# A change to a kernel

A Trainium2 kernel in raw Bass. Each change is traced through the code before it is run; then its result is given, and at the end why.

## The inputs

From the reference program:

~~~python
D_MODEL = 1024
BATCH = 1
SEQ = 128
DEPTH = 1
DEC_BATCH = 1
DEC_SEQ = 512
PAST_LEN = 256
GRID_W = 64
D_MIX = D_MODEL
D_RWKV = D_MIX // 2
D_CONV = D_MIX - D_RWKV
HEAD_DIM = 64
N_RWKV_HEADS = D_RWKV // HEAD_DIM
CONV_WIDTH = 31
LORA_W = 64
LORA_A = 64
LORA_G = 128
N_GROUPS = 4
N_EXP_PER_GROUP = 8
N_EXPERTS = N_GROUPS * N_EXP_PER_GROUP
TOP_K = 2
D_EXPERT = 256
N_MOD = 6
RMS_EPS = 1e-6
LN_EPS = 1e-5
GN_EPS = 64e-5
SHIFT_COLS = 3 * D_RWKV + LORA_W + LORA_A
IN_COLS = SHIFT_COLS + LORA_G + 2 * D_CONV
kernel_name = 'hymba_rwkv7_conformer_hmoe_diffusion_step'
~~~

The reference program's inputs, by name, type and shape:

~~~text
x_prompt: float32 [1, 128, 1024]
x_sample: float32 [1, 512, 1024]
state_rwkv: float32 [1, 1, 2, 8, 64, 64]
c: float32 [1, 1024]
c_ctx: float32 [1024]
ada_w: float32 [1, 1024, 6144]
ada_b: float32 [1, 6144]
norm1_g: float32 [1, 1024]
w_in: float32 [1, 1024, 2816]
tshift_mu: float32 [1, 2, 1664]
decay_w0: float32 [1, 2, 512]
decay_lora_b: float32 [1, 2, 64, 512]
iclr_a0: float32 [1, 2, 512]
iclr_lora_b: float32 [1, 2, 64, 512]
key_k: float32 [1, 2, 512]
key_a: float32 [1, 2, 512]
bonus_r_k: float32 [1, 2, 8, 64]
gate_lora_b: float32 [1, 128, 512]
gn_g: float32 [1, 512]
gn_b: float32 [1, 512]
conv_dw_w: float32 [1, 31, 512]
conv_dw_b: float32 [1, 512]
conv_ln_g: float32 [1, 512]
conv_ln_b: float32 [1, 512]
w_out: float32 [1, 1024, 1024]
norm2_g: float32 [1, 1024]
router_group_w: float32 [1, 1024, 4]
router_group_b: float32 [1, 4]
router_expert_w: float32 [1, 1024, 32]
router_expert_b: float32 [1, 32]
expert_w_gate: float32 [1, 32, 1024, 256]
expert_w_up: float32 [1, 32, 1024, 256]
expert_w_down: float32 [1, 32, 256, 1024]
final_norm_g: float32 [1024]
~~~

## The kernel

This version passes the check below. Parts that the changes do not touch are left out, as marked.

~~~python
from contextlib import ExitStack
import concourse.bass as bass
from concourse import mybir
F32 = mybir.dt.float32
I32 = mybir.dt.int32
U32 = mybir.dt.uint32
ALU = mybir.AluOpType
ACT = mybir.ActivationFunctionType
AX_X = mybir.AxisListType.X
P = 128
D = 1024
KD = D // P
TP, TS = 128, 512
T = TP + TS
TILES = T // P
# ... lines 16 to 22 left out
NEXP, NGRP, EPG, DE = 32, 4, 8, 256
# ... lines 24 to 29 left out
CT = T + 15
# ... lines 31 to 46 left out
class Chain:
    def __init__(self, eng, sem):
        self.eng, self.sem, self.n = eng, sem, 0
    def __call__(self, ins):
        self.n += 1
        ins.then_inc(self.sem, 1)
        self.eng.wait_ge(self.sem, self.n)
    def announce(self, ins, sem, n):
        ins.then_inc(sem, 1)
        self.eng.wait_ge(sem, n)
def build(nc, ins, consts, pos, outs):
    ctx = ExitStack()
    with ctx:
        def sem(name):
            return ctx.enter_context(nc.semaphore(name))
# ... lines 62 to 64 left out
        arena = ctx.enter_context(nc.sbuf_tensor("arena", [P, ARENA], F32))
        psum = [ctx.enter_context(nc.psum_tensor(f"bank{i}", [P, 512], F32)) for i in range(8)]
        def view(off, *shape):
            n = 1
            for s in shape:
                n *= s
            v = arena[:, off:off + n]
            if len(shape) == 2:
                v = v.rearrange("p (a b) -> p a b", b=shape[1])
            if len(shape) == 3:
                v = v.rearrange("p (a b c) -> p a b c", b=shape[1], c=shape[2])
            return v
# ... lines 77 to 79 left out
            def take(self, *shape):
                n = 1
                for s in shape:
                    n *= s
                off = self.at
                self.at += n
                assert self.at <= self.end, (self.at, self.end)
                return view(off, *shape)
# ... lines 88 to 95 left out
        def const(name):
            return cst[:, COFF[name]:COFF[name] + dict(CONSTS)[name]]
        ident, headones, ones = const("ident"), const("headones"), const("ones")
# ... lines 99 to 139 left out
        NADA, NWIN = 3, 5
# ... lines 141 to 150 left out
        regt = Region(wbase, wbase + 2 * D)
        adab, modblk = regt.take(2, 512), regt.take(2, 512)
        condP = view(set1_end, KD, 32)
        regh = Region(set1_at, set1_end)
        hT = regh.take(KD, T)
        wring = regh.take(NWIN, KD, P)
# ... lines 157 to 166 stand in the diff
        d_self, a_self, g_self = sem("vector_step"), sem("scalar_step"), sem("pool_step")
        s_silu, s_gst = sem("cond_silu_done"), sem("gate_sigmoids_stored")
        s_rowsT = sem("rows_transposed")
# ... lines 170 to 192 left out
        def ada_load(m):
            sp = nc.sync
            if m >= NADA:
                sp.wait_ge(s_adamm, m - NADA + 1)
            sp.dma_start(adaw[:, m % NADA], ins["ada_w"][m]).then_inc(s_adaw[m % NADA], 16)
            if m >= 4:
# ... lines 199 to 202 left out
                sp.dma_start(adab[0:2, m % 2],
                             ins["ada_b"][0:1, m * 512:(m + 1) * 512].broadcast_to([2, 512])).then_inc(s_adab[m % 2], 16)
# ... lines 205 to 207 left out
        def sp_front():
            sp = nc.sync
            sp.dma_start(cst, consts).then_inc(s_const, 16)
            sp.dma_start(crow[0:8, :], ins["c_ctx"].rearrange("(k p) -> k p", p=P)).then_inc(s_rows, 16)
            sp.dma_start(crow[8:16, :], ins["c"][0].rearrange("(k p) -> k p", p=P)).then_inc(s_rows, 16)
# ... lines 213 to 239 left out
        def z_taken_by_scalar(chain, n):
# ... lines 241 to 243 left out
            if kind == "ca":
                act.wait_ge(s_zeva, n)
                act.sem_inc(s_zeva, 1)
                return
            act.wait_ge(s_zmm, n + 1)
            if kind == "gate":
                chain(nc.scalar.activation(gbuf[:, 0:HALF], lo[:, 0:HALF], ACT.Sigmoid))
                nc.scalar.activation(gbuf[:, HALF:T], hi[:, 0:HALF], ACT.Sigmoid).then_inc(s_zeva, 1)
# ... lines 252 to 264 left out
            nc.scalar.activation(dst[:, ZS:ZS + HALF - TP], lo[:, TP:HALF], ACT.Copy).then_inc(s_zeva, 1)
        def act_front():
# ... lines 267 to 286 left out
            act.dma_start(lorab[0:64], ins["decay_lora_b"][0].rearrange("o l c -> l o c")).then_inc(s_lora, 16)
            act.dma_start(lorab[64:128], ins["iclr_lora_b"][0].rearrange("o l c -> l o c")).then_inc(s_lora, 16)
            act.wait_ge(s_rows, ROWS_ALL)
            nc.scalar.activation(crow[0:16, :], crow[0:16, :], ACT.Silu).then_inc(s_silu, 1)
# ... lines 291 to 309 left out
            for k in range(4):
                for c, cols in enumerate((slice(0, P), slice(P, T))):
                    ins_ = nc.scalar.activation(hT[:, k, cols], hT[:, k, cols], ACT.Identity,
                                                bias=modcol[:, 0, 2 * k + c:2 * k + c + 1],
                                                scale=modcol[:, 1, 2 * k + c:2 * k + c + 1])
# ... lines 315 to 320 left out
        def mod_block(chain, m):
            dve, i = nc.vector, m - 4
            dve.wait_ge(s_modT, m + 1)
            dve.wait_ge(s_adab[m % 2], 16 * (i // 2 + 1))
# ... lines 325 to 328 left out
        def z_taken_by_vector(chain, n):
# ... lines 330 to 332 left out
            if kind in ("gate", "cb"):
                dve.sem_inc(s_zevd, 1)
# ... lines 335 to 409 left out
        def ada_block(m):
            pe = nc.tensor
            pe.wait_ge(s_adaw[m % NADA], 16 * (m // NADA + 1))
# ... lines 413 to 446 left out
        def pe_front():
# ... lines 448 to 453 left out
            nc.tensor.transpose(psum[3][:, at:at + 16], crow[0:16, :], ident[0:16, 0:16]).then_inc(s_rowsT, 1)
# ... lines 455 to 487 left out
        def current(z, seg):
            d, _, off, n, _ = seg
            return z[:, off:off + n][:, ::-1] if d else z[:, off:off + n]
        def previous(z, seg):
            d, _, off, n, _ = seg
# ... lines 493 to 575 left out
        for _ev, _u, _ in order("pe"):
# ... lines 577 to 604 left out
        def sp_mix():
            sp = nc.sync
            for ev, u, i in order("sp"):
# ... lines 608 to 642 left out
                elif ev == "final":
# ... lines 644 to 646 left out
                    sp.dma_start(gateb, ins["gate_lora_b"][0]).then_inc(s_gateb, 16)
# ... lines 648 to 657 left out
        def act_mix(chain):
            act = nc.scalar
            for ev, u, i in order("act"):
# ... lines 661 to 666 left out
                if ev == "xl":
                    act.wait_ge(s_zeva, ZDONE[12])
                    act.wait_ge(s_zevd, ZDONE[12])
                    for d in range(2):
                        for n, (off, ln, at) in enumerate([(ZP, TP, 0), (ZS, TS, TP)]):
                            seg = (d, 0, off, ln, 0)
                            c = PAR["mu"] + 13 * d + 12
                            chain.announce(nc.scalar.activation(xlora[:, d, at:at + ln], previous(zlora, seg), ACT.Copy,
                                                                scale=par[:, c:c + 1]), s_xlA, 2 * d + n + 1)
# ... lines 676 to 681 left out
                if ev in ("shift_r", "shift_k", "shift_v"):
# ... lines 683 to 687 left out
                    X = (XR, XK, VP[:, C:])[m]
# ... lines 689 to 711 left out
                elif ev == "square":
                    act.wait_ge(s_shiftD, 3 * u + 2)
                    for n, s in enumerate(segs):
                        ins_ = nc.scalar.activation(T0[:, s[4]:s[4] + s[3]], XK[:, s[4]:s[4] + s[3]], ACT.Square,
                                                    scale=pcol("kk", s[0], s[1]))
# ... lines 717 to 778 left out
        def dve_mix(chain):
# ... lines 780 to 784 left out
            for ev, u, i in order("dve"):
# ... lines 786 to 822 left out
                elif ev in ("shift_r", "shift_k", "shift_v"):
                    m = ("shift_r", "shift_k", "shift_v").index(ev)
                    X = (XR, XK, VP[:, C:])[m]
# ... lines 826 to 1011 left out
        def pe_mix():
            pe = nc.tensor
            for ev, u, i in order("pe"):
# ... lines 1015 to 1157 left out
                elif ev == "final":
                    pe.wait_ge(s_ST, step_at(u, 1) + u + 2)
                    for a in range(8):
                        mm = nc.tensor.transpose(psum[6 + a // 4][0:64, (a % 4) * P:(a % 4 + 1) * P],
                                                 ST[:, 0, a, :], ident)
                    mm.then_inc(s_fin, 1)
        EXPERT = 3 * 2048
        NB = 5
# ... lines 1166 to 1178 stand in the diff
        rstd = regs.take(CT)
        g1b, gain2, sh2b = regs.take(2, D), regs.take(2, D), regs.take(2, D)
        h2 = regs.take(D)
        xtmp, xsq, sq_pos = regs.take(D), regs.take(D), regs.take(D)
        rw_, rw_e, rb = regs.take(KD, 4), regs.take(KD, 32), regs.take(36)
        h2T = view(zbase + 3 * PAIRS * ZT + ZT, KD, P)
        routing = Region(ebuf[NB - 1], ebuf[NB - 1] + 4 * CT + 3 * CT)
        h2d = dram("tokens_for_experts", [T, D])
        slots = dram("slots", [NSLOT * P, 4], I32)
        yexp = dram("expert_rows", [2 * T, D])
# ... lines 1189 to 1203 left out
        def sp_out():
# ... lines 1205 to 1212 left out
            sp.dma_start(rw_, ins["router_group_w"][0].rearrange("(k p) n -> p k n", p=P)).then_inc(s_rw, 16)
            sp.dma_start(rw_e, ins["router_expert_w"][0].rearrange("(k p) n -> p k n", p=P)).then_inc(s_rw, 16)
            sp.dma_start(rb[:, 0:4], ins["router_group_b"].broadcast_to([P, 4])).then_inc(s_rw, 16)
            sp.dma_start(rb[:, 4:36], ins["router_expert_b"].broadcast_to([P, 32])).then_inc(s_rw, 16)
            for i in range(TILES):
                sp.dma_start(x2[:, i], tok_src(i)).then_inc(s_x2in, 16)
            for c in range(2):
                for dst, m in ((g1b, 2), (sh2b, 3), (gain2, 4)):
# ... lines 1221 to 1241 stand in the diff
            pe.wait_ge(s_finc, 1)
            for j in range(PAIRS + 1):
                if j < PAIRS:
# ... lines 1245 to 1392 left out
        def act_out(chain):
# ... lines 1394 to 1416 left out
            for j in range(4):
                act.wait_ge(s_cn, j + 1)
                g, b_ = PAR["clg"] + j, PAR["clb"] + j
                chain.announce(nc.scalar.activation(conv[:, j], conv[:, j], ACT.Silu, bias=par[:, b_:b_ + 1],
                                                  scale=par[:, g:g + 1]), s_mixc, j + 1)
            for i in range(TILES):
# ... lines 1423 to 1432 left out
                act.dma_start(h2d[i * P:(i + 1) * P, :], h2).then_inc(s_h2st, 16)
# ... lines 1434 to 1438 left out
        oh = routing.take(2, TILES, 32)
        ohg = routing.take(TILES, 4)
        sel, seq_ = routing.take(TILES, 32), routing.take(TILES, 32)
        both, base = routing.take(TILES, 32), routing.take(TILES + 1, 32)
        pick = routing.take(2, TILES, 32)
        iot = routing.take(32)
        mx, mn = routing.take(2, TILES), routing.take(2, TILES)
# ... lines 1446 to 1452 stand in the diff
        ent = routing.take(NLANE, 4)
        sloti = routing.take(NLANE)
        initt = routing.take(NSLOT, 4)
        MISS = 1 << 20
        NG = 4
# ... lines 1458 to 1474 stand in the diff
            "slot_blank_ready", "slots_blank", "slots_filled", "slots_read", "overflow_list_ready"))
        s_gat = [sem(f"expert_rows_gathered{b}") for b in range(NG)]
        s_escat = [sem(f"expert_out_scattered{b}") for b in range(2)]
        s_fst = [sem(f"final_stored{b}") for b in range(NF)]
        s_et, s_eTa, s_eTd = (sem(n) for n in (
            "expert_rows_turned", "xeT_low_ready", "xeT_high_ready"))
        s_gu, s_silu2, s_hid, s_ht, s_hT, s_edown, s_eoa, s_eod = (sem(n) for n in (
# ... lines 1482 to 1485 left out
        s_ovgo = sem("overflow_dma_may_start")
        s_fg, s_xf, s_fout = sem("final_gains_landed"), sem("final_sum_ready"), sem("final_ready")
        from concourse.bass import IndirectOffsetOnAxis as At
        def dve_route(chain):
            dve = nc.vector
            B5 = [P, TILES, 32]
            iotam = const("expiota")
# ... lines 1493 to 1531 left out
            tot = psum[3][:, 0:160].rearrange("p (i e) -> p i e", e=32)
            for i in range(TILES):
                chain(nc.vector.tensor_tensor(base[:, i + 1], base[:, i], tot[:, i], ALU.add))
# ... lines 1535 to 1564 stand in the diff
            for k in range(2):
                chain(nc.vector.tensor_copy(e2[:, k * TILES:(k + 1) * TILES, 0], tok))
                ins_ = nc.vector.tensor_scalar(e2[:, k * TILES:(k + 1) * TILES, 1], tok, float(k * T), None, ALU.add)
# ... lines 1568 to 1573 stand in the diff
            chain(nc.vector.tensor_tensor(ovc, inc.unsqueeze(1).broadcast_to(so), m_, ALU.is_gt))
            chain(nc.vector.tensor_tensor(ova, ova, ovc, ALU.mult))
# ... lines 1576 to 1584 stand in the diff
            act.wait_ge(s_mx, 1)
            chain.announce(nc.scalar.activation(gexp, gexp, ACT.Exp), s_ge, 1)
            act.wait_ge(s_mx, 2)
# ... lines 1588 to 1592 left out
            nc.tensor.matmul(psum[2][:, 0:160], const("before"), flat, start=True, stop=True)
            nc.tensor.matmul(psum[3][:, 0:160], ones, flat, start=True, stop=True).then_inc(s_rank, 1)
        def pool_route(chain):
            pool = nc.gpsimd
            pool.wait_ge(s_tinit0, 1)
            pool.dma_start(slots.rearrange("(p a) b -> p a b", p=P), initt.bitcast(I32)).then_inc(s_tinit, 16)
# ... lines 1599 to 1603 left out
            for n in range(NLANE):
                pool.indirect_dma_start(out=slots, out_offset=At(ap=sloti[:, n:n + 1].bitcast(U32), axis=0),
                                        in_=ent[:, n, :].bitcast(I32), in_offset=None).then_inc(s_scat, 16)
        def act_table():
            act = nc.scalar
            act.wait_ge(s_scat, 16 * NLANE)
            act.dma_start(tab.bitcast(I32), slots.rearrange("(p a) b -> p a b", p=P)).then_inc(s_tab, 16)
        def gather(pool, n):
# ... lines 1612 to 1759 stand in the diff
                pe.wait_ge(s_gat[n % NG], 16 * (n // NG + 1))
                if n:
                    pe.wait_ge(s_eTa, n)
                    pe.wait_ge(s_eTd, n)
                for c in range(KD):
                    mm = nc.tensor.transpose(psum[c // 4][:, (c % 4) * P:(c % 4 + 1) * P], xe[:, n % NG, c::KD], ident)
                mm.then_inc(s_et, 1)
# ... lines 1767 to 1780 stand in the diff
            def down(n):
                pe.wait_ge(s_hid, n + 1)
                if n:
                    pe.wait_ge(s_hT, n)
                for c in range(2):
                    mm = nc.tensor.transpose(psum[4][:, c * P:(c + 1) * P], hid[:, n % 2, c::2], ident)
                mm.then_inc(s_ht, 1)
                pe.wait_ge(s_hT, n + 1)
# ... lines 1789 to 1809 stand in the diff
            act = nc.scalar
            def turned(n):
                act.wait_ge(s_et, n + 1)
                if n >= 2:
                    act.wait_ge(s_gu, n - 1)
                chain.announce(nc.scalar.activation(xeT[:, n % 2, 0:4], psum[0][:, :].rearrange("p (k t) -> p k t", t=P),
                                                  ACT.Copy), s_eTa, n + 1)
            def out(n):
                act.wait_ge(s_edown, n + 1)
# ... lines 1819 to 1831 stand in the diff
            dve = nc.vector
            def turned(n):
                dve.wait_ge(s_et, n + 1)
                if n >= 2:
                    dve.wait_ge(s_gu, n - 1)
                chain.announce(nc.vector.tensor_copy(xeT[:, n % 2, 4:8], psum[1][:, :].rearrange("p (k t) -> p k t", t=P)),
                             s_eTd, n + 1)
            def out(n):
# ... lines 1840 to 1857 stand in the diff
            return outs["y_prompt"][0] if i == 0 else outs["y_sample"][0, (i - 1) * P:i * P, :]
        def sp_end():
            sp = nc.sync
            for c in range(2):
                sp.dma_start(g2b[:, c], modrows[c:c + 1, 5 * D:6 * D].broadcast_to([P, D])).then_inc(s_fg, 16)
            sp.dma_start(fgain, ins["final_norm_g"].rearrange("(o n) -> o n", o=1).broadcast_to([P, D])
                         ).then_inc(s_fg, 16)
            for i in range(TILES):
                if i >= NF:
                    sp.wait_ge(s_fst[i % NF], 16 * (i // NF))
                for k, dst in enumerate((ya, yb)):
                    sp.dma_start(dst[:, i % NF], yexp[k * T + i * P:k * T + (i + 1) * P, :]).then_inc(s_fin_in[i % NF], 16)
# ... lines 1870 to 1907 left out
        @block.sync
        def _(sp):
# ... lines 1910 to 1920 stand in the diff
            for n in range(4, NEXP):
                experts_load(n)
# ... lines 1923 to 1925 left out
        def _(act):
# ... lines 1927 to 1935 left out
        def _(dve):
# ... lines 1937 to 1944 left out
        def _(pool):
# ... lines 1946 to 1953 left out
        def _(pe):
# ... lines 1955 to 1960 left out
def _constants():
# ... lines 1962 to 1973 left out
    c["ovi"] = np.tile(np.arange(24), (P, 1))
# ... lines 1975 to 2010 left out
~~~

## The check

Each version is built for the chip and then run in the instruction-level simulator with its race detector on. The run must end, and the outputs must be finite and agree with the reference within bounds. A version can fail by a data race, a semaphore race, a deadlock, NaN or inf, wrong values, a read of memory that it has not written, or a refusal by the build. The simulator fills memory that was never written with NaN and refuses most reads of bytes that still belong to an earlier tile. The race detector takes semaphore waits and drains, with what follows from them, as order. Queue order serves between TensorE's matmuls and transposes, except in the row-tile case below; on another engine it does not order a compute instruction's write after an earlier compute instruction's read, whatever the distance. It also counts as data races, when nothing orders them, two engines on one PSUM bank and 32-partition quadrant, reads included; two matmuls from different row tiles of one tiling mode into one bank and quadrant; and two Pool instructions in which different Q7 cores both read or both write the same 16 partitions, the cores being counted from each operand's start partition. A wait on an engine's compute instruction covers its earlier compute instructions. Most reads of SBUF or PSUM bytes last written under another tensor's name are refused, padding included.

## Change 1, to the kernel above

~~~diff
--- before.py
+++ after.py
@@ -157,10 +157,9 @@
         modrows = dram("modrows", [2, 6 * D])
         gsigd = dram("gate_sigmoids", [P, T])
         s_const, s_rows, s_lora = sem("constants_landed"), sem("rows_landed"), sem("lora_landed")
-        s_adaw = s_gtab = [sem(f"ada_block_or_gather_table_landed{b}") for b in range(NADA)]
-        s_adab = s_ptab = [sem(f"ada_bias_or_scatter_table_landed{b}") for b in range(2)]
+        s_adaw = [sem(f"ada_block_landed{b}") for b in range(NADA)]
+        s_adab = [sem(f"ada_bias_landed{b}") for b in range(2)]
         s_win = s_egu = [sem(f"w_in_or_gate_up_landed{b}") for b in range(NWIN)]
-        GTAB_FROM, PTAB_FROM = 4 * 16, 4 * 16
         EGU_FROM = [16 * len(range(b, 22, NWIN)) for b in range(NWIN)]
         s_xt = [sem(f"tokens_landed{b}") for b in range(TILES)]
         s_modst = [sem(f"mod_block_stored{b}") for b in range(2)]
@@ -1166,13 +1165,25 @@
         ebuf = [ARENA - (n + 1) * EXPERT for n in range(NB)]
         regp = Region(wbase, ebuf[NB - 1])
         x2 = regp.take(TILES, D)
-        NPAIR = NEXP // 2
         CAP = P // 2
+        NHOT = 6
+        NPAIR = (NEXP - NHOT) // 2
+        NTILE = NHOT + 1 + NPAIR
+        SECOND = NHOT + NPAIR
+        ROWS = [(0, (0,)), (1, (0,))]
+        for m in range(NPAIR):
+            ROWS.append((NHOT + 1 + m, (NHOT + m, SECOND + m)))
+            if m % 2 and m // 2 < NHOT - 1:
+                ROWS.append((m // 2 + 2, (m // 2 + 1,)))
+        LOADS = []
+        for _tile, _ranks in ROWS:
+            LOADS += [k for k in _ranks if k not in LOADS]
+        LAST_USE = {k: n for n, (_tile, _ranks) in enumerate(ROWS) for k in _ranks}
         NOV = 20
-        NSLOT = NPAIR + NOV
-        OVER = [CAP + P * c for c in range(5)]
+        NSLOT = NTILE + NOV
         tab = regp.take(NSLOT, 4)
         ovid = regp.take(24)
+        eid = regp.take(32)
         regs = Region(ebuf[NB - 1], ebuf[1])
         conv = regs.take(4, CT)
         sq2 = regs.take(2, CT)
@@ -1221,21 +1232,20 @@
                     sp.dma_start(dst[:, c], modrows[c:c + 1, m * D:(m + 1) * D].broadcast_to([P, D])
                                  ).then_inc(s_modb, 16)
             sp.dma_start(h2, ins["norm2_g"].broadcast_to([P, D])).then_inc(s_modb, 16)
-        def expert_of(i):
-            return i // 2 + NPAIR * (i % 2)
         def experts_load(i):
             sp = nc.sync
             b = ebuf[i % NB]
-            done = (i - NB) // 2 + 1
+            e = sp.value_load(eid[0:1, LOADS[i]:LOADS[i] + 1].bitcast(I32), min_val=0, max_val=NEXP - 1)
             for m, name in enumerate(("expert_w_gate", "expert_w_up", "expert_w_down")):
                 if i >= NB:
+                    done = LAST_USE[LOADS[i - NB]] + 1
                     if m == 0:
                         sp.wait_ge(s_gu, done)
                     if m == 2:
                         sp.wait_ge(s_edown, done)
                 landed = s_edw[i % NB] if m == 2 else s_egu[i % NB]
-                sp.dma_start(view(b + 2048 * m, 2048), ins[name][0, expert_of(i)].rearrange("(p c) f -> p (c f)", p=P)
-                             ).then_inc(landed, 16)
+                sp.dma_start(view(b + 2048 * m, 2048), ins[name][0, bass.ds(e, 1)].rearrange(
+                    "o (p c) f -> p (o c f)", p=P)).then_inc(landed, 16)
         def pe_out():
             pe = nc.tensor
             pe.wait_ge(s_YS, step_at(NU - 1, 2))
@@ -1446,7 +1456,10 @@
         gexp = routing.take(TILES, 4)
         t1, t2, t3, t4 = (routing.take(TILES) for _ in range(4))
         r_, ob, kk_, big, tl = (routing.take(2, TILES) for _ in range(5))
+        aa, cap0, dd, isov, row0 = (routing.take(2, TILES) for _ in range(5))
         nt, inc, ovb = routing.take(32), routing.take(32), routing.take(32)
+        key, rank, at_, ce, t32 = (routing.take(32) for _ in range(5))
+        cmp_ = routing.take(32, 32)
         ova, ovc = routing.take(NOV, 32), routing.take(NOV, 32)
         oint = routing.take(24)
         ovn = routing.take(12)
@@ -1458,17 +1471,20 @@
         regm = Region(zbase, wbase)
         xe, xeT = regm.take(NG, D), regm.take(2, KD, P)
         hid, hidT = regm.take(2, 256), regm.take(2, 2, P)
-        eo = regm.take(2, D)
-        gtab, stab, ptab = regm.take(2, 4), regm.take(2, 4), regm.take(2, 4)
-        OVBUF = [ebuf[2], ebuf[3]]
+        eo = regm.take(3, D)
+        rtab = regm.take(4)
+        OVB = NEXP % NB
+        OVSTEP = 8
         rege = Region(zbase, wbase)
         NF = 3
         ya, yb = rege.take(NF, D), rege.take(NF, D)
         g2b, fgain, fsq = rege.take(2, D), rege.take(D), rege.take(D)
         s_edw = [sem(f"expert_down_landed{b}") for b in range(NB)]
-        s_stab = [sem(f"overflow_scale_table_landed{b}") for b in range(2)]
-        OV_LOADS = [len(range(2 + s, NEXP, NB)) for s in range(2)]
-        OV_GATHERS = NPAIR // NG
+        s_rtab = sem("round_table_landed")
+        s_ids = sem("experts_by_rank_ready")
+        OV_LOADS = len(range(OVB, NEXP, NB))
+        OV_GATHERS = len(range(0, NTILE, NG))
+        OV_SCATTERS = len(range(0, NTILE - 2, 2))
         s_mx, s_ge, s_oh, s_rank, s_ent = (sem(n) for n in (
             "gate_logits_centred", "gate_exponentials", "experts_picked", "ranks_summed", "slot_entries_ready"))
         s_tinit0, s_tinit, s_scat, s_tab, s_ovst = (sem(n) for n in (
@@ -1535,30 +1551,45 @@
             chain(nc.vector.tensor_tensor(both, psum[2][:, 0:160].rearrange("p (i e) -> p i e", e=32),
                                           base[:, 0:TILES], ALU.add))
             n_e = base[:, TILES]
-            chain(nc.vector.tensor_scalar(nt, n_e, float(OVER[0]), None, ALU.is_gt))
-            for c in OVER[1:]:
-                chain(nc.vector.scalar_tensor_tensor(nt, n_e, float(c), nt, ALU.is_gt, ALU.add))
+            w3 = [P, 32, 32]
+            chain(nc.vector.scalar_tensor_tensor(key, n_e, 32.0, iotam, ALU.mult, ALU.subtract))
+            chain(nc.vector.tensor_tensor(cmp_, key.unsqueeze(1).broadcast_to(w3), key.unsqueeze(2).broadcast_to(w3),
+                                          ALU.is_gt))
+            chain(nc.vector.tensor_reduce(rank, cmp_, AX_X, ALU.add))
+            chain(nc.vector.tensor_scalar(t32, rank, float(SECOND), float(CAP * NSLOT - NPAIR), ALU.is_ge, ALU.mult))
+            chain(nc.vector.scalar_tensor_tensor(at_, rank, 1.0, rank, ALU.is_ge, ALU.add))
+            chain(nc.vector.tensor_tensor(at_, at_, t32, ALU.add))
+            chain(nc.vector.tensor_scalar(ce, rank, float(NHOT), float(P - CAP), ALU.is_lt, ALU.mult))
+            chain(nc.vector.tensor_scalar(t32, rank, 1.0, float(P), ALU.is_lt, ALU.mult))
+            chain(nc.vector.scalar_tensor_tensor(ce, ce, float(CAP), t32, ALU.add, ALU.add))
+            chain(nc.vector.tensor_tensor(t32, n_e, ce, ALU.subtract))
+            chain(nc.vector.tensor_scalar(nt, t32, 0.0, None, ALU.is_gt))
+            for c in range(1, 5):
+                chain(nc.vector.scalar_tensor_tensor(nt, t32, float(P * c), nt, ALU.is_gt, ALU.add))
             chain(nc.vector.tensor_tensor_scan(inc, const("ones")[:, 0:32], nt, 0.0, ALU.mult, ALU.add))
             chain(nc.vector.tensor_tensor(ovb, inc, nt, ALU.subtract))
             four = [P, 2, TILES, 32]
             chain(nc.vector.tensor_tensor(pick, oh, both.unsqueeze(1).broadcast_to(four), ALU.mult))
             chain(nc.vector.tensor_reduce(r_, pick, AX_X, ALU.add))
-            chain(nc.vector.tensor_tensor(pick, oh, ovb.unsqueeze(1).unsqueeze(1).broadcast_to(four), ALU.mult))
-            chain(nc.vector.tensor_reduce(ob, pick, AX_X, ALU.add))
-            chain(nc.vector.tensor_scalar(kk_, r_, float(OVER[0]), None, ALU.is_ge))
-            for c in OVER[1:]:
-                chain(nc.vector.scalar_tensor_tensor(kk_, r_, float(c), kk_, ALU.is_ge, ALU.add))
-            chain(nc.vector.tensor_scalar(mn, mn, 64.0, None, ALU.add))
-            chain(nc.vector.tensor_scalar(big, mn, float(NPAIR), float(CAP * NSLOT - NPAIR), ALU.is_ge, ALU.mult))
-            chain(nc.vector.tensor_tensor(mn, mn, big, ALU.add))
-            chain(nc.vector.tensor_scalar(big, kk_, 1.0, None, ALU.min))
-            chain(nc.vector.tensor_tensor(tl, ob, kk_, ALU.add))
-            chain(nc.vector.scalar_tensor_tensor(tl, tl, float(NPAIR - 1 + (P - CAP) * NSLOT), mn,
-                                                 ALU.add, ALU.subtract))
-            chain(nc.vector.tensor_tensor(tl, tl, big, ALU.mult))
-            chain(nc.vector.tensor_tensor(tl, tl, mn, ALU.add))
-            chain(nc.vector.scalar_tensor_tensor(tl, r_, float(NSLOT), tl, ALU.mult, ALU.add))
-            chain(nc.vector.scalar_tensor_tensor(tl, kk_, float(-P * NSLOT), tl, ALU.mult, ALU.add))
+            for per_expert, per_row in ((at_, aa), (ovb, ob)):
+                chain(nc.vector.tensor_tensor(pick, oh, per_expert.unsqueeze(1).unsqueeze(1).broadcast_to(four), ALU.mult))
+                chain(nc.vector.tensor_reduce(per_row, pick, AX_X, ALU.add))
+            chain(nc.vector.tensor_scalar(big, aa, float(NHOT + 1), float(P - CAP), ALU.is_lt, ALU.mult))
+            chain(nc.vector.tensor_scalar(cap0, aa, 1.0, float(P), ALU.is_lt, ALU.mult))
+            chain(nc.vector.scalar_tensor_tensor(big, big, float(CAP), cap0, ALU.add, ALU.add))
+            chain(nc.vector.tensor_tensor(dd, r_, big, ALU.subtract))
+            chain(nc.vector.tensor_scalar(isov, dd, 0.0, None, ALU.is_ge))
+            chain(nc.vector.tensor_scalar(kk_, dd, float(P), None, ALU.is_ge))
+            for c in range(2, 5):
+                chain(nc.vector.scalar_tensor_tensor(kk_, dd, float(P * c), kk_, ALU.is_ge, ALU.add))
+            chain(nc.vector.scalar_tensor_tensor(cap0, r_, float(P), cap0, ALU.is_ge, ALU.mult))
+            chain(nc.vector.scalar_tensor_tensor(row0, r_, float(NSLOT), aa, ALU.mult, ALU.add))
+            chain(nc.vector.scalar_tensor_tensor(row0, cap0, (1.0 - P * NSLOT) / P, row0, ALU.mult, ALU.add))
+            chain(nc.vector.scalar_tensor_tensor(tl, dd, float(NSLOT), ob, ALU.mult, ALU.add))
+            chain(nc.vector.scalar_tensor_tensor(tl, kk_, 1.0 - P * NSLOT, tl, ALU.mult, ALU.add))
+            chain(nc.vector.scalar_tensor_tensor(tl, tl, float(NTILE), row0, ALU.add, ALU.subtract))
+            chain(nc.vector.tensor_tensor(tl, tl, isov, ALU.mult))
+            chain(nc.vector.tensor_tensor(tl, tl, row0, ALU.add))
             chain(nc.vector.tensor_copy(sloti.bitcast(I32), tl.rearrange("p a b -> p (a b)")))
             tok = const("lanes")[:, 0:TILES]
             e2 = ent.bitcast(I32)
@@ -1568,6 +1599,11 @@
                 if k == 0:
                     chain(ins_)
             chain.announce(ins_, s_ent, 1)
+            chain(nc.vector.tensor_tensor(cmp_, rank.unsqueeze(1).broadcast_to(w3), iot.unsqueeze(2).broadcast_to(w3),
+                                          ALU.is_equal))
+            chain(nc.vector.tensor_tensor(cmp_, cmp_, iot.unsqueeze(1).broadcast_to(w3), ALU.mult))
+            chain(nc.vector.tensor_reduce(key, cmp_, AX_X, ALU.add))
+            chain.announce(nc.vector.tensor_copy(eid.bitcast(I32), key), s_ids, 1)
             so = [P, NOV, 32]
             m_ = const("ovi")[:, 0:NOV].unsqueeze(2).broadcast_to(so)
             chain(nc.vector.tensor_tensor(ova, ovb.unsqueeze(1).broadcast_to(so), m_, ALU.is_le))
@@ -1576,9 +1612,7 @@
             chain(nc.vector.tensor_tensor(ova, ova, iot.unsqueeze(1).broadcast_to(so), ALU.mult))
             chain(nc.vector.tensor_reduce(oint[:, 0:NOV], ova, AX_X, ALU.add))
             chain(nc.vector.tensor_copy(ovid[:, 0:NOV].bitcast(I32), oint[:, 0:NOV]))
-            chain(nc.vector.tensor_scalar(ovn[:, 0:NOV // 2], const("ovi")[:, 0:NOV:2], inc[:, 31:32], None, ALU.is_lt))
-            chain(nc.vector.tensor_reduce(ovn[:, 10:11], ovn[:, 0:NOV // 2], AX_X, ALU.add))
-            chain(nc.vector.tensor_scalar(ovn[:, 10:11], ovn[:, 10:11], 1.0, None, ALU.max))
+            chain(nc.vector.tensor_scalar(ovn[:, 10:11], inc[:, 31:32], 1.0, None, ALU.max))
             chain.announce(nc.vector.tensor_copy(ovid[:, 23:24].bitcast(I32), ovn[:, 10:11]), s_ovst, 1)
         def act_route(chain):
             act = nc.scalar
@@ -1612,148 +1646,129 @@
             if n >= NG:
                 pool.wait_ge(s_et, n - NG + 1)
             pool.indirect_dma_start(out=xe[:, n % NG], out_offset=None, in_=h2d,
-                                    in_offset=At(ap=tab[:, n, 0:1].bitcast(U32), axis=0),
+                                    in_offset=At(ap=tab[:, ROWS[n][0], 0:1].bitcast(U32), axis=0),
                                     bounds_check=T - 1, oob_is_err=False).then_inc(s_gat[n % NG], 16)
+        def scatter(pool, n):
+            pool.wait_ge(s_eoa, n + 1)
+            pool.wait_ge(s_eod, n + 1)
+            pool.indirect_dma_start(out=yexp, out_offset=At(ap=tab[:, ROWS[n][0], 1:2].bitcast(U32), axis=0),
+                                    in_=eo[:, n % 2], in_offset=None,
+                                    bounds_check=2 * T - 1, oob_is_err=False).then_inc(s_escat[n % 2], 16)
         def pool_experts(chain):
             pool = nc.gpsimd
             pool.wait_ge(s_tab, 16)
             pool.wait_ge(s_h2st, 16 * TILES)
             for n in range(NG - 1):
                 gather(pool, n)
-            for n in range(NPAIR):
-                if n + NG - 1 < NPAIR:
+            for n in range(NTILE - 2):
+                if n + NG - 1 < NTILE:
                     gather(pool, n + NG - 1)
-                if n >= NPAIR - 2:
-                    continue
-                pool.wait_ge(s_eoa, n + 1)
-                pool.wait_ge(s_eod, n + 1)
-                pool.indirect_dma_start(out=yexp, out_offset=At(ap=tab[:, n, 1:2].bitcast(U32), axis=0),
-                                        in_=eo[:, n % 2], in_offset=None,
-                                        bounds_check=2 * T - 1, oob_is_err=False).then_inc(s_escat[n % 2], 16)
+                scatter(pool, n)
+            gather(pool, NTILE - 1)
         def overflow_rounds(engine):
             engine.wait_ge(s_ovst, 1)
-            return engine.value_load(ovid[0:1, 23:24].bitcast(I32), min_val=1, max_val=NOV // 2)
+            return engine.value_load(ovid[0:1, 23:24].bitcast(I32), min_val=1, max_val=NOV)
         def slot_column(n):
             return slots.rearrange("(p a) b -> p a b", p=P)[:, bass.ds(n, 1), :]
         def sp_overflow():
             sp = nc.sync
             rounds = overflow_rounds(sp)
+            free = LAST_USE[LOADS[NEXP - NB]] + 1
+            assert NTILE - free < OVSTEP
             with sp.Fori(0, rounds) as i:
-                for s in range(2):
-                    sp.wait_ge(s_et, i * 2 + (NPAIR - 1 + s))
-                    sp.dma_start(gtab[:, s:s + 1].bitcast(I32), slot_column(i * 2 + (NPAIR + s))).then_inc(s_gtab[s], 16)
-                for s in range(2):
-                    sp.wait_ge(s_edown, i * 2 + (NPAIR - 1 + s))
-                    e = sp.value_load(ovid[0:1, bass.ds(i * 2 + s, 1)].bitcast(I32), min_val=0, max_val=NEXP - 1)
-                    for j, name in enumerate(("expert_w_gate", "expert_w_up", "expert_w_down")):
-                        sp.dma_start(view(OVBUF[s] + 2048 * j, 2048), ins[name][0, bass.ds(e, 1)].rearrange(
-                            "o (p c) f -> p (o c f)", p=P)).then_inc(s_edw[2 + s] if j == 2 else s_egu[2 + s], 16)
-                    sp.wait_ge(s_escat[s], i * 16 + 8 * (NPAIR - 2))
-                    sp.dma_start(ptab[:, s:s + 1].bitcast(I32), slot_column(i * 2 + (NPAIR - 2 + s))).then_inc(s_ptab[s], 16)
-                    sp.wait_ge(s_eoa, i * 2 + (NPAIR - 1 + s))
-                    sp.wait_ge(s_eod, i * 2 + (NPAIR - 1 + s))
-                    sp.dma_start(stab[:, s:s + 1].bitcast(I32), slot_column(i * 2 + (NPAIR + s))).then_inc(s_stab[s], 16)
-            for s in range(2):
-                sp.wait_ge(s_escat[s], rounds * 16 + 8 * (NPAIR - 2))
-                sp.dma_start(ptab[:, s:s + 1].bitcast(I32), slot_column(rounds * 2 + (NPAIR - 2 + s))).then_inc(s_ptab[s], 16)
-            for s in range(2):
-                sp.wait_ge(s_escat[s], rounds * 16 + 8 * NPAIR)
+                sp.wait_ge(s_edown, i * OVSTEP + free)
+                e = sp.value_load(ovid[0:1, bass.ds(i, 1)].bitcast(I32), min_val=0, max_val=NEXP - 1)
+                for j, name in enumerate(("expert_w_gate", "expert_w_up", "expert_w_down")):
+                    sp.dma_start(view(ebuf[OVB] + 2048 * j, 2048), ins[name][0, bass.ds(e, 1)].rearrange(
+                        "o (p c) f -> p (o c f)", p=P)).then_inc(s_edw[OVB] if j == 2 else s_egu[OVB], 16)
+            sp.wait_ge(s_escat[0], rounds * 16 + 16 * (OV_SCATTERS + 1))
+            sp.wait_ge(s_escat[1], 8 * NTILE)
         def pool_overflow():
             pool = nc.gpsimd
             rounds = overflow_rounds(pool)
             last_token, last_row = pool.to_reg(T - 1), pool.to_reg(2 * T - 1)
-            def scatter(s, i):
-                pool.wait_ge(s_ptab[s], i * 16 + (PTAB_FROM + 16))
-                pool.wait_ge(s_eoa, i * 2 + (NPAIR - 1 + s))
-                pool.wait_ge(s_eod, i * 2 + (NPAIR - 1 + s))
+            with pool.Fori(0, rounds) as i:
+                pool.wait_ge(s_escat[0], i * 16 + 16 * OV_SCATTERS)
+                pool.dma_start(rtab.unsqueeze(1).bitcast(I32), slot_column(i + NTILE)).then_inc(s_rtab, 16)
+                pool.wait_ge(s_rtab, i * 16 + 16)
+                pool.wait_ge(s_et, i * OVSTEP + (NTILE - NG + 1))
                 pool.sem_inc(s_ovgo, 1)
-                pool.indirect_dma_start(out=yexp, out_offset=At(ap=ptab[:, s, 1:2].bitcast(U32), axis=0),
-                                        in_=eo[:, s], in_offset=None,
-                                        bounds_check=last_row, oob_is_err=False).then_inc(s_escat[s], 16)
-            with pool.Fori(0, rounds) as i:
-                for s in range(2):
-                    pool.wait_ge(s_gtab[s], i * 16 + (GTAB_FROM + 16))
-                    pool.wait_ge(s_et, i * 2 + (NPAIR - 1 + s))
-                    pool.sem_inc(s_ovgo, 1)
-                    pool.indirect_dma_start(out=xe[:, s], out_offset=None, in_=h2d,
-                                            in_offset=At(ap=gtab[:, s, 0:1].bitcast(U32), axis=0),
-                                            bounds_check=last_token, oob_is_err=False).then_inc(s_gat[s], 16)
-                for s in range(2):
-                    scatter(s, i)
-            for s in range(2):
-                scatter(s, rounds)
+                pool.indirect_dma_start(out=xe[:, 0], out_offset=None, in_=h2d,
+                                        in_offset=At(ap=rtab[:, 0:1].bitcast(U32), axis=0),
+                                        bounds_check=last_token, oob_is_err=False).then_inc(s_gat[0], 16)
+                pool.wait_ge(s_eoa, i + (NTILE + 1))
+                pool.wait_ge(s_eod, i + (NTILE + 1))
+                pool.sem_inc(s_ovgo, 1)
+                pool.indirect_dma_start(out=yexp, out_offset=At(ap=rtab[:, 1:2].bitcast(U32), axis=0),
+                                        in_=eo[:, 2], in_offset=None,
+                                        bounds_check=last_row, oob_is_err=False).then_inc(s_escat[0], 16)
+            scatter(pool, NTILE - 2)
+            scatter(pool, NTILE - 1)
         def pe_overflow():
             pe = nc.tensor
             with pe.Fori(0, overflow_rounds(pe)) as i:
-                for s in range(2):
-                    pe.wait_ge(s_gat[s], i * 16 + 16 * (OV_GATHERS + 1))
-                    pe.wait_ge(s_eTa, i * 2 + (NPAIR + s))
-                    pe.wait_ge(s_eTd, i * 2 + (NPAIR + s))
-                    for c in range(KD):
-                        mm = nc.tensor.transpose(psum[c // 4][:, (c % 4) * P:(c % 4 + 1) * P], xe[:, s, c::KD], ident)
-                    mm.then_inc(s_et, 1)
-                    pe.wait_ge(s_eTa, i * 2 + (NPAIR + s + 1))
-                    pe.wait_ge(s_eTd, i * 2 + (NPAIR + s + 1))
-                    pe.wait_ge(s_egu[2 + s], i * 32 + (EGU_FROM[2 + s] + 32 * OV_LOADS[s] + 32))
-                    pe.wait_ge(s_hid, i * 2 + (NPAIR + s - 1))
-                    gu, _ = wview(OVBUF[s])
-                    for c in range(KD):
-                        mm = nc.tensor.matmul(psum[2 + s][:, :], xeT[:, s, c], gu[:, :, c, :],
-                                              start=(c == 0), stop=(c == KD - 1))
-                    mm.then_inc(s_gu, 1)
-                for s in range(2):
-                    pe.wait_ge(s_hid, i * 2 + (NPAIR + s + 1))
-                    pe.wait_ge(s_hT, i * 2 + (NPAIR + s))
+                pe.wait_ge(s_gat[0], i * 16 + 16 * (OV_GATHERS + 1))
+                pe.wait_ge(s_eTa, i + NTILE)
+                pe.wait_ge(s_eTd, i + NTILE)
+                for c in range(KD):
+                    mm = nc.tensor.transpose(psum[c // 4][:, (c % 4) * P:(c % 4 + 1) * P], xe[:, 0, c::KD], ident)
+                mm.then_inc(s_et, OVSTEP)
+                pe.wait_ge(s_eTa, i + (NTILE + 1))
+                pe.wait_ge(s_eTd, i + (NTILE + 1))
+                pe.wait_ge(s_egu[OVB], i * 32 + (EGU_FROM[OVB] + 32 * OV_LOADS + 32))
+                pe.wait_ge(s_hid, i + NTILE)
+                gu, wd = wview(ebuf[OVB])
+                for c in range(KD):
+                    mm = nc.tensor.matmul(psum[2][:, :], xeT[:, 0, c], gu[:, :, c, :], start=(c == 0), stop=(c == KD - 1))
+                mm.then_inc(s_gu, 1)
+                pe.wait_ge(s_hid, i + (NTILE + 1))
+                pe.wait_ge(s_hT, i + NTILE)
+                for c in range(2):
+                    mm = nc.tensor.transpose(psum[4][:, c * P:(c + 1) * P], hid[:, 0, c::2], ident)
+                mm.then_inc(s_ht, 1)
+                pe.wait_ge(s_hT, i + (NTILE + 1))
+                pe.wait_ge(s_eoa, i + NTILE)
+                pe.wait_ge(s_eod, i + NTILE)
+                pe.wait_ge(s_edw[OVB], i * 16 + (16 * OV_LOADS + 16))
+                for h in range(2):
                     for c in range(2):
-                        mm = nc.tensor.transpose(psum[4][:, c * P:(c + 1) * P], hid[:, s, c::2], ident)
-                    mm.then_inc(s_ht, 1)
-                    pe.wait_ge(s_hT, i * 2 + (NPAIR + s + 1))
-                    pe.wait_ge(s_eoa, i * 2 + (NPAIR + s))
-                    pe.wait_ge(s_eod, i * 2 + (NPAIR + s))
-                    pe.wait_ge(s_edw[2 + s], i * 16 + (16 * OV_LOADS[s] + 16))
-                    _, wd = wview(OVBUF[s])
-                    for h in range(2):
-                        for c in range(2):
-                            mm = nc.tensor.matmul(psum[5 + h][:, :], hidT[:, s, c], wd[:, c, h * 512:(h + 1) * 512],
-                                                  start=(c == 0), stop=(c == 1))
-                    mm.then_inc(s_edown, 1)
+                        mm = nc.tensor.matmul(psum[5 + h][:, :], hidT[:, 0, c], wd[:, c, h * 512:(h + 1) * 512],
+                                              start=(c == 0), stop=(c == 1))
+                mm.then_inc(s_edown, OVSTEP)
         def act_overflow():
             act = nc.scalar
             with act.Fori(0, overflow_rounds(act)) as i:
-                for s in range(2):
-                    act.wait_ge(s_et, i * 2 + (NPAIR + s + 1))
-                    act.wait_ge(s_gu, i * 2 + (NPAIR + s - 1))
-                    nc.scalar.activation(xeT[:, s, 0:4], psum[0][:, :].rearrange("p (k t) -> p k t", t=P),
-                                         ACT.Copy).then_inc(s_eTa, 1)
-                    act.wait_ge(s_gu, i * 2 + (NPAIR + s + 1))
-                    nc.scalar.activation(hid[:, s], psum[2 + s][:, 0:256], ACT.Silu).then_inc(s_silu2, 1)
-                for s in range(2):
-                    act.wait_ge(s_edown, i * 2 + (NPAIR + s + 1))
-                    act.wait_ge(s_stab[s], i * 16 + 16)
-                    act.wait_ge(s_escat[s], i * 16 + 8 * NPAIR)
-                    nc.scalar.activation(eo[:, s, 0:512], psum[5][:, :], ACT.Copy, scale=stab[:, s, 2:3]).then_inc(s_eoa, 1)
+                act.wait_ge(s_et, i * OVSTEP + (NTILE + OVSTEP))
+                act.wait_ge(s_gu, i + NTILE)
+                nc.scalar.activation(xeT[:, 0, 0:4], psum[0][:, :].rearrange("p (k t) -> p k t", t=P),
+                                     ACT.Copy).then_inc(s_eTa, 1)
+                act.wait_ge(s_gu, i + (NTILE + 1))
+                nc.scalar.activation(hid[:, 0], psum[2][:, 0:256], ACT.Silu).then_inc(s_silu2, 1)
+                act.wait_ge(s_edown, i * OVSTEP + (NTILE + OVSTEP))
+                act.wait_ge(s_rtab, i * 16 + 16)
+                act.wait_ge(s_escat[0], i * 16 + 16 * OV_SCATTERS)
+                nc.scalar.activation(eo[:, 2, 0:512], psum[5][:, :], ACT.Copy, scale=rtab[:, 2:3]).then_inc(s_eoa, 1)
         def dve_overflow():
             dve = nc.vector
             with dve.Fori(0, overflow_rounds(dve)) as i:
-                for s in range(2):
-                    dve.wait_ge(s_et, i * 2 + (NPAIR + s + 1))
-                    dve.wait_ge(s_gu, i * 2 + (NPAIR + s - 1))
-                    nc.vector.tensor_copy(xeT[:, s, 4:8], psum[1][:, :].rearrange("p (k t) -> p k t", t=P)
-                                          ).then_inc(s_eTd, 1)
-                    dve.wait_ge(s_silu2, i * 2 + (NPAIR + s + 1))
-                    nc.vector.tensor_tensor(hid[:, s], hid[:, s], psum[2 + s][:, 256:512], ALU.mult).then_inc(s_hid, 1)
-                for s in range(2):
-                    dve.wait_ge(s_ht, i * 2 + (NPAIR + s + 1))
-                    nc.vector.tensor_copy(hidT[:, s], psum[4][:, 0:256].rearrange("p (k t) -> p k t", t=P)
-                                          ).then_inc(s_hT, 1)
-                    dve.wait_ge(s_edown, i * 2 + (NPAIR + s + 1))
-                    dve.wait_ge(s_stab[s], i * 16 + 16)
-                    dve.wait_ge(s_escat[s], i * 16 + 8 * NPAIR)
-                    nc.vector.tensor_scalar(eo[:, s, 512:1024], psum[6][:, :], stab[:, s, 2:3], None, ALU.mult
-                                            ).then_inc(s_eod, 1)
+                dve.wait_ge(s_et, i * OVSTEP + (NTILE + OVSTEP))
+                dve.wait_ge(s_gu, i + NTILE)
+                nc.vector.tensor_copy(xeT[:, 0, 4:8], psum[1][:, :].rearrange("p (k t) -> p k t", t=P)).then_inc(s_eTd, 1)
+                dve.wait_ge(s_silu2, i + (NTILE + 1))
+                nc.vector.tensor_tensor(hid[:, 0], hid[:, 0], psum[2][:, 256:512], ALU.mult).then_inc(s_hid, 1)
+                dve.wait_ge(s_ht, i + (NTILE + 1))
+                nc.vector.tensor_copy(hidT[:, 0], psum[4][:, 0:256].rearrange("p (k t) -> p k t", t=P)).then_inc(s_hT, 1)
+                dve.wait_ge(s_edown, i * OVSTEP + (NTILE + OVSTEP))
+                dve.wait_ge(s_rtab, i * 16 + 16)
+                dve.wait_ge(s_escat[0], i * 16 + 16 * OV_SCATTERS)
+                nc.vector.tensor_scalar(eo[:, 2, 512:1024], psum[6][:, :], rtab[:, 2:3], None, ALU.mult).then_inc(s_eod, 1)
         def wview(b):
             gu = view(b, 4096).rearrange("p (m c f) -> p m c f", m=2, c=KD)
             return gu, view(b + 4096, 2, D)
+        def column_tiles(n):
+            ranks = ROWS[n][1]
+            w = P // len(ranks)
+            return [(slice(w * j, w * j + w), ebuf[LOADS.index(k) % NB]) for j, k in enumerate(ranks)]
         def pe_experts():
             pe = nc.tensor
             def turn(n):
@@ -1767,14 +1782,14 @@
             def gate_up(n):
                 pe.wait_ge(s_eTa, n + 1)
                 pe.wait_ge(s_eTd, n + 1)
-                for i in (2 * n, 2 * n + 1):
+                for k in ROWS[n][1]:
+                    i = LOADS.index(k)
                     pe.wait_ge(s_egu[i % NB], EGU_FROM[i % NB] + 32 * (i // NB + 1))
                 if n >= 2:
                     pe.wait_ge(s_hid, n - 1)
                 for c in range(KD):
-                    for e in range(2):
-                        r = slice(CAP * e, CAP * e + CAP)
-                        gu, _ = wview(ebuf[(2 * n + e) % NB])
+                    for r, b in column_tiles(n):
+                        gu, _ = wview(b)
                         mm = nc.tensor.matmul(psum[2 + n % 2][r, :], xeT[:, n % 2, c, r], gu[:, :, c, :],
                                               start=(c == 0), stop=(c == KD - 1))
                 mm.then_inc(s_gu, 1)
@@ -1789,21 +1804,21 @@
                 if n:
                     pe.wait_ge(s_eoa, n)
                     pe.wait_ge(s_eod, n)
-                for i in (2 * n, 2 * n + 1):
+                for k in ROWS[n][1]:
+                    i = LOADS.index(k)
                     pe.wait_ge(s_edw[i % NB], 16 * (i // NB + 1))
                 for h in range(2):
                     for c in range(2):
-                        for e in range(2):
-                            r = slice(CAP * e, CAP * e + CAP)
-                            _, wd = wview(ebuf[(2 * n + e) % NB])
+                        for r, b in column_tiles(n):
+                            _, wd = wview(b)
                             mm = nc.tensor.matmul(psum[5 + h][r, :], hidT[:, n % 2, c, r], wd[:, c, h * 512:(h + 1) * 512],
                                                   start=(c == 0), stop=(c == 1))
                 mm.then_inc(s_edown, 1)
             pe.wait_ge(s_ent, 1)
             turn(0)
-            for n in range(NPAIR):
+            for n in range(NTILE):
                 gate_up(n)
-                if n + 1 < NPAIR:
+                if n + 1 < NTILE:
                     turn(n + 1)
                 down(n)
         def act_experts(chain):
@@ -1819,13 +1834,13 @@
                 if n >= 2:
                     act.wait_ge(s_escat[n % 2], 16 * (n // 2))
                 chain.announce(nc.scalar.activation(eo[:, n % 2, 0:512], psum[5][:, :], ACT.Copy,
-                                                  scale=tab[:, n, 2:3]), s_eoa, n + 1)
+                                                  scale=tab[:, ROWS[n][0], 2:3]), s_eoa, n + 1)
             act.wait_ge(s_tab, 16)
             turned(0)
-            for n in range(NPAIR):
+            for n in range(NTILE):
                 act.wait_ge(s_gu, n + 1)
                 chain.announce(nc.scalar.activation(hid[:, n % 2], psum[2 + n % 2][:, 0:256], ACT.Silu), s_silu2, n + 1)
-                if n + 1 < NPAIR:
+                if n + 1 < NTILE:
                     turned(n + 1)
                 out(n)
         def dve_experts(chain):
@@ -1840,18 +1855,18 @@
                 dve.wait_ge(s_edown, n + 1)
                 if n >= 2:
                     dve.wait_ge(s_escat[n % 2], 16 * (n // 2))
-                chain.announce(nc.vector.tensor_scalar(eo[:, n % 2, 512:1024], psum[6][:, :], tab[:, n, 2:3], None,
+                chain.announce(nc.vector.tensor_scalar(eo[:, n % 2, 512:1024], psum[6][:, :], tab[:, ROWS[n][0], 2:3], None,
                                                      ALU.mult), s_eod, n + 1)
             dve.wait_ge(s_tab, 16)
             turned(0)
-            for n in range(NPAIR):
+            for n in range(NTILE):
                 dve.wait_ge(s_silu2, n + 1)
                 chain.announce(nc.vector.tensor_tensor(hid[:, n % 2], hid[:, n % 2], psum[2 + n % 2][:, 256:512],
                                                      ALU.mult), s_hid, n + 1)
                 dve.wait_ge(s_ht, n + 1)
                 chain.announce(nc.vector.tensor_copy(hidT[:, n % 2], psum[4][:, 0:256].rearrange("p (k t) -> p k t", t=P)),
                              s_hT, n + 1)
-                if n + 1 < NPAIR:
+                if n + 1 < NTILE:
                     turned(n + 1)
                 out(n)
         def tok_dst(i):
@@ -1910,11 +1925,9 @@
             sp_front()
             sp_mix()
             sp_out()
-            for n in range(2):
-                experts_load(n)
-            sp.wait_ge(s_mx, 1)
+            sp.wait_ge(s_ids, 1)
             sp.wait_ge(s_h2st, 16 * TILES)
-            for n in range(2, 4):
+            for n in range(4):
                 experts_load(n)
             sp.wait_ge(s_ovst, 1)
             sp.wait_ge(s_tab, 16)
~~~

### Trace

1. Hunks in order.
 - Semaphores: `s_adaw` and `s_adab` lose their aliases.
 - Layout: NHOT=6, the `ROWS`/`LOADS` tables, NSLOT, and `eid`.
 - `experts_load`: the expert id comes from `value_load`.
 - Routing scratch: `cmp_`, `key`, `rank` and others are added.
 - `regm`: `eo` gets 3 slots and `rtab` replaces three tables. Overflow constants change.
 - `dve_route`: new slot arithmetic, and `s_ids`.
 - Pool: gathers and scatters are rewritten.
 - Overflow: one expert per round on all engines.
 - `pe_experts`, `act_experts`, `dve_experts`: `NTILE` trips, with one or two column tiles.
 - Sync: it waits on `s_ids` before any load.

2. Tables by hand. NPAIR=13, NTILE=20, SECOND=19, NSLOT=40. `ROWS` by n: 0:(0), 1:(0), 2:(6,19), 3:(7,20), 4:(1), 5:(8,21), 6:(9,22), 7:(2), and so on up to 16:(5), 17:(16,29), 18:(17,30), 19:(18,31). That is 20 entries, and `LOADS` holds 32 ranks (0,6,19,7,20,1,8,21,...,18,31). Load 5 takes buffer 0, so `done = LAST_USE[0]+1 = 2`, met after row 1. Load 27 is rank 29, used last in row 17. The wait values rise with i, and no row needs a load that waits on that same row.

3. Does the routing region still fit? Its end is 7*CT = 4585 words. The takes are 180 (`lg`, among the lines left out), then 1384 (oh to mx, mn), then 20+20+50+50+96+160+1024+1280+24+12 = 2736, then 40+10+160 = 210, for 4510. That leaves 75 words, 300 bytes. It lies inside `ebuf[4]`, loaded first by load 4, which follows `sp.wait_ge(s_ovst, 1)` and `sp.wait_ge(s_tab, 16)`. `eid` is taken from `regp`, outside that buffer.

4. `regm` takes 4096+2048+512+512+3072+4 = 10244 words. `rege`, over the same bounds, already takes 6144+2048+1024+1024 = 10240. The region's end is not printed, so four words beyond a known fit stay open, with nothing printed that refuses them.

5. Are loads 2 and 3 safe without the `s_mx` wait? They overwrite `regs`. `s_ids` is announced on Vector later in `dve_route` than the ranks that rest on the logits, and `sp.wait_ge(s_h2st, 16 * TILES)` stays. The new wait is the later one. `eid` is written in full by `tensor_copy(eid.bitcast(I32), key)`, which carries the `s_ids` increment, before any `value_load`.

6. Slot arithmetic. Rank 0 gives `at_` 0 and rank 6 gives 7. Rank 19 gives 20 + 64*40 - 13 = 7 + 64*40, which is lane 64 of tile 7. `ce` is 256 for rank 0, 128 for ranks 1 to 5, and 64 otherwise. Rank 0 with r>=128 adds 128*(1-5120)/128, moving to tile 1 with its lane reduced by 128. Overflow gives 40*dd + ob + kk*(1-5120) + 20, a slot from tile 20 on. Each agrees with `ROWS`.

7. Pool loop, first trips. Before the loop `for n in range(NG - 1): gather(pool, n)` issues 0, 1, 2, with NG still 4. The loop is `for n in range(NTILE - 2)`, n = 0..17, with `if n + NG - 1 < NTILE: gather(pool, n + NG - 1)`. n=0 issues 3; n=9 issues 12; n=15 issues 18; n=16 gives 19 < 20 and issues 19; n=17 gives 20 and issues none. Every tile 0..19 has then been gathered once.

8. After the loop stands `gather(pool, NTILE - 1)`, which is gather 19 again. Could the loop have stopped short of 19? Step 7 shows n=16 issues it. So `xe[:, 3]` is written twice for tile 19, and `s_gat[3]` receives increments for 3, 7, 11, 15, 19, 19: 96 rather than 80.

9. What orders the second gather? Its own wait is `s_et >= 19-4+1 = 16`, already required for the first copy; it covers only the transposes of tile 15. Before it on Pool stands `scatter(pool, 17)`, waiting on `s_eoa >= 18` and `s_eod >= 18`, that is, on `out(17)`. Tensor's order is gate_up(17), turn(18), down(17), gate_up(18), turn(19), down(18). So `out(17)` follows down(17), which precedes turn(19). Nothing there says that turn(19) has read `xe[:, 3, c::KD]`.

10. On the other side, turn(19) waits for `s_gat[3] >= 16*(19//4+1) = 80`, which the first gather alone can supply. Its transposes can therefore read `xe[:, 3]` while the second gather writes it. No Pool wait before the second gather reads `s_gat[3]` or follows turn(19)'s wait for 80, so the two gathers' writes to the same bytes are unordered too. The Trainium skill's DMA page says two DMAs through one queue are not ordered and only the full completion count is an order. The rows would hold the same values, so numbers need not change, but the accesses race on every run.

11. Is it also a semaphore race? `s_gat[3]` can climb from 64 by either copy, so the 80 can be met by a mixture, and the last 16 are unordered with Tensor's wait. This arises from the same line. In time, out(17) comes long after the first copy was issued, and the second copy's write into `xe[:, 3]` precedes its completion increment.

12. Other counts. OV_GATHERS=5 (0,4,8,12,16), so `s_gat[0]` reaches 96 in round 0, as Tensor awaits. OV_SCATTERS=9; `s_escat[0]` ends at 16*(9+rounds+1), and `s_escat[1]` at 160 = 8*NTILE. OVB=2, OV_LOADS=6, `free`=18, and NTILE-free=2 < OVSTEP. Round 1 then waits for `s_edown` 26, reached only at 28.

13. Overflow order: Pool's round 0 waits for `s_escat[0] >= 144`, all issued in the loop; out(18) needs 144 and out(19) needs 144 on the other slot, both available. `rtab` is rewritten only after the previous round's scatter completes, and `eo[:, 2]` has its own `s_escat[0]` wait. The deferred scatters 18 and 19 read `eo[:, 0]` and `eo[:, 1]`, which overflow leaves alone. No cycle appears.

14. Column tiles: a single rank uses slice 0:128 and a pair uses 0:64 and 64:128. Both are legal column positions, and all share full-K row tiles, so PSUM is ordered by Tensor's own queue.

15. Weighing: the certain fault is the repeated gather of tile 19, which rewrites `xe[:, 3]` unordered with the first gather and with turn(19). The semaphore fault on `s_gat[3]` has the same cause and is met with or after it; the bytes clash before the extra count arrives. The open space question is weaker. The forecast is a data race, with a semaphore race as the alternative.

Verdict before the run: it fails with a data race (chance of passing: 6 in 100).

### Result

The version failed with a data race.

~~~text
RaceCondition: Single-core race (core 0)
WRITE(arena) without proper synchronization with prior op WRITE(arena) that updates expert_rows_gathered3 to 80, but this WRITE only waited on expert_rows_gathered3 >= 64. Both are SDMA packets (numbered per (queue, engine) ring, over the whole run, in the order their producers registered them): prior is packets on SWDGE queue 0 (qPoolDynamic) engines 0,1,2,3,4,5,6,7,8,9,10,11,12,13,14,15 (#54 on engine 0); current is packets on SWDGE queue 0 (qPoolDynamic) engines 0,1,2,3,4,5,6,7,8,9,10,11,12,13,14,15 (#57 on engine 0): same ring (engine 0), but no packet from #54 up to (not including) #57 ca [cut]
Prior Instruction I-5690 :  PL DMACopy out=[dt.float32@arena_set+5646:[[53200, 128], [1, 1024]]] in=[dt.float32@tokens_for_experts_set:[[1024, 640], [1, 1024]], dt.uint32@arena_set+19969:[[53200, 128], [1, 1]], R[Pool_val_639_5688]] queue=qPoolDynamic mode=Copy oob_is_err=False cce_op=AluOpType.bypass single_packet=False ant_dge_precooked=False  update:S[expert_rows_gathered3]+=16
Current Instruction I-5704 :  PL DMACopy out=[dt.float32@arena_set+5646:[[53200, 128], [1, 1024]]] in=[dt.float32@tokens_for_experts_set:[[1024, 640], [1, 1024]], dt.uint32@arena_set+19969:[[53200, 128], [1, 1]], R[Pool_val_639_5702]] queue=qPoolDynamic mode=Copy oob_is_err=False cce_op=AluOpType.bypass single_packet=False ant_dge_precooked=False  update:S[expert_rows_gathered3]+=16
~~~

## Trying a fix

Steps 8 to 10 found it: I-5690 is tile 19's gather from the loop, raising `expert_rows_gathered3` to 80, and I-5704 is the repeat after it, ordered only after 64. The cut tail withholds nothing needed. The repeat must go; a wait would keep a redundant gather.

~~~diff
--- before.py
+++ after.py
@@ -1665,5 +1665,4 @@
                     gather(pool, n + NG - 1)
                 scatter(pool, n)
-            gather(pool, NTILE - 1)
         def overflow_rounds(engine):
             engine.wait_ge(s_ovst, 1)
~~~

The loop issues gather 19 at n=16, so every tile is still gathered once. `s_gat[3]` ends at 80, which turn(19) awaits, and `s_gat[0]` stays at 80 before the rounds. Build and space are already proven by the run reaching the race. The risk is the overflow code, which the stopped run had not shown clean: its recounted waits on `s_et`, `s_edown` and `s_escat` agree, so a hidden fault there seems unlikely. Chance of passing: 85 in 100.

The patched version passed the check.

The run confirms the deletion: the deferred scatters and the overflow code met no fault in this check either (the patched version was not run on a chip). The patch cures the fault and gives up nothing of the change, neither its tile layout nor the prefetch of three tiles. The other place to mend is the guard in the loop: `n + NG - 1 < NTILE - 1` would leave tile 19 to the call after the loop; this was not run.

## Why change 1 failed

A write to a buffer needs an order after the earlier write there, and Pool's queue gives none between two DMAs. The Trainium skill's DMA page says so, and says that only the full completion count shows that data has landed.

Before the change the loop ran to `NPAIR` and skipped the last two scatters by `continue`, placed after the gather, so each tile was gathered once and nothing followed the loop.

On a chip (not run) the copies carry the same rows, so the double write alone is likely harmless. But they share one semaphore, and that page reports stale reads when two DMAs in flight do so. Damage would need the first copy still in flight after out(17), which is not settled.

The trace in hindsight. The forecast was right. Steps 7 to 10 decided it and hold. Step 3 used 10 for `NLANE`, whose definition is left out, and step 4 left the end of `regm` open; since the program was built and ran, that space doubt is settled. The second fault named in step 11, mixed increments on `s_gat[3]`, comes from the same line and is absent from the patched version, where five gathers give 80.

To carry over. When a loop that prefetches ahead gets new bounds, list every index issued before, inside and after it. An index issued twice puts two DMAs on one buffer and one semaphore, unordered unless a wait or an explicit drain puts the second after the first's completion.
